# A change to a kernel

A Trainium2 kernel in raw Bass. Each change is traced through the code before it is run; then its result is given, and at the end why.

## The inputs

From the reference program:

~~~python
D_MODEL = 1024
BATCH = 1
SEQ = 256
DEPTH = 2
HEAD_DIM = 64
DSA_HEADS = 4
DSA_TOPK = 256
IDX_HEADS = 8
IDX_DIM = 32
FOX_HEADS = 6
NSA_HEADS = 6
NSA_KV_GROUPS = 2
NSA_HPG = NSA_HEADS // NSA_KV_GROUPS
NSA_CMP_LEN = 32
NSA_CMP_STRIDE = 16
NSA_SEL_BLOCK = 64
NSA_SEL_N = 16
NSA_WINDOW = 512
NSA_Q_BLOCK = 64
Q_BLOCK = 128
ROPE_THETA = 10000.0
LN_EPS = 1e-5
ALPHA = (2.0 * DEPTH) ** 0.25
BETA = (8.0 * DEPTH) ** -0.25
DSA_W = DSA_HEADS * HEAD_DIM
FOX_W = FOX_HEADS * HEAD_DIM
NSA_W = NSA_HEADS * HEAD_DIM
NSA_KV_W = NSA_KV_GROUPS * HEAD_DIM
MIX_W = DSA_W + FOX_W + NSA_W
IN_WIDTH = sum(w for _, w in IN_SPLITS)
MIX_WIDTH = D_MODEL
CONV_WIDTH = MIX_WIDTH // 2
CONV_GROUPS = 4
CONV_WIN = 31
DN_WIDTH = MIX_WIDTH - CONV_WIDTH
DN_HEADS = 4
DN_HEAD_DIM = DN_WIDTH // DN_HEADS
SHORT_CONV = 4
CHUNK = 64
D_FF_DENSE = 2816
N_EXPERTS = 8
TOP_K = 2
D_FF_EXPERT = 3584
N_DENSE = (DEPTH + 1) // 2
N_MOE = DEPTH // 2
DEEPNORM_ALPHA = (2 * DEPTH) ** 0.25
def setup_inputs(seed=0):
    out = dict(first_inputs(seed))
    for name, value in second_inputs(seed + 1).items():
        if name != "x":
            out[name + "_2"] = value
    return out
def setup_inputs(seed=0):
    import zlib
    import numpy as np
    out = dict(_drawn_inputs(seed))
    spreads = {}
    factors = {'b_ada': 8.0,
     'cmp_pe': 8.0,
     'ln_g': 2.718,
     'ln_b': 2.946,
     'conv_dw_b_2': 5.875,
     'conv_ln_g_2': 5.596,
     'conv_ln_b_2': 7.428,
     'out_norm_g_2': 8.0}
    for name, (base, spread) in spreads.items():
        noise = np.random.default_rng([zlib.crc32(name.encode()), seed]).standard_normal(out[name].shape)
        drawn = base * np.exp(spread * noise) if base else spread * noise
        out[name] = __import__('jax').numpy.asarray(drawn.astype(out[name].dtype))
    for name, factor in factors.items():
        out[name] = (out[name] * factor).astype(out[name].dtype)
    return out
~~~

## The kernel

This version passes the check below. Parts that the changes do not touch are left out, as marked.

~~~python
import math
from contextlib import ExitStack
import numpy as np
import concourse.bass as bass
from concourse import mybir
P = 128
D = 1024
T = 256
NT = T // P
KD = D // P
DEPTH = 2
HD = 64
# ... lines 13 to 39 left out
    for _n, _ in _names:
# ... lines 41 to 49 left out
NE = 8
D_FE = 3584
KE = D_FE // P
RING = 5
SLOT = KD * 512
# ... lines 55 to 64 stand in the diff
    parts, later = {}, {}
    parts["ident"] = (row == col).astype(np.float32)
    parts["causal"] = np.where(col <= row, 0.0, NEG).astype(np.float32)
# ... lines 68 to 71 left out
        half = dim // 2
# ... lines 73 to 103 left out
    at = {}
# ... lines 105 to 116 left out
        self.bank, self.fill, self.free_before, self.free_after = bank, fill, free_before, free_after
# ... lines 118 to 120 left out
    def add(self, name, bank, frees=1):
        self.fills[bank] += 1
        before = self.frees[bank]
# ... lines 124 to 142 left out
GATE_BY, NEXT_FROM, NEXT_BY = 7, 4, 16
MIX_COL = {"dsa": 0, "fox": 256, "cmp": 640, "win": 640, "slc": 640}
GATE_OF = {"cmp": 0, "slc": 1, "win": 2}
ROPES = [("iq", 2, P, IDX_DIM), ("ik", 1, IDX_DIM, IDX_DIM), ("dq", 2, P, HD), ("dk", 1, HD, HD),
# ... lines 147 to 153 left out
    def add(name, bank, frees=1):
# ... lines 155 to 186 left out
        for half in range(2):
# ... lines 188 to 202 left out
NFF = D_FF // FF_PART
NDOWN = -(-KF // 4)
def plan_mixer(jobs, m):
    def add(name, bank, frees=1):
# ... lines 207 to 235 left out
    def add(name, bank, frees=1):
# ... lines 237 to 245 left out
    def add(name, bank, frees=1):
# ... lines 247 to 254 left out
def build(nc, A, out_dram):
# ... lines 256 to 267 left out
    loads, load_at, loaded, counts = [], {}, {}, [0] * RING
# ... lines 269 to 308 left out
    with ctx:
        def sb(name, shape, dtype=fp32):
            return place[0].enter_context(nc.sbuf_tensor(name, shape, dtype))
        place = [ctx]
        semaphores = {}
        def S(name):
            if name not in semaphores:
                semaphores[name] = ctx.enter_context(nc.semaphore(name))
            return semaphores[name]
        shared = ExitStack()
        place[0] = shared
        ring = sb("ring", [P, RING, SLOT])
        uT = sb("uT", [P, KD, T])
        shared.close()
        place[0] = ctx
        ring_r = sb("ring_r", [P, RING, SLOT], fp32r)
# ... lines 325 to 333 left out
        items = sb("items", [P, 4 * NE + 1], mybir.dt.int32)
        first = ExitStack()
        place[0] = first
# ... lines 337 to 370 left out
        place[0] = second
# ... lines 372 to 408 left out
        place[0] = third
        ff_hi = sb("ff_hi", [P, 2, SLOT], fp32r)
        u_hi, u_lo = uT_r, sb("u_lo", [P, KD, T], fp32r)
        h_hi, h_lo = sb("h_hi", [P, KF, T], fp32r), sb("h_lo", [P, KF, T], fp32r)
        hs = sb("hs", [P, 2, 512])
        z3 = uT[:, :, :].rearrange("p k t -> p (k t)").rearrange("p (i n) -> p i n", i=NT)
# ... lines 415 to 424 stand in the diff
        pickT = sb("pickT", [P, NT, P])
        logits, best = sb("logits", [P, NT, NE]), sb("best", [P, NT, 8])
        best_at, best_f = sb("best_at", [P, NT, 8], mybir.dt.uint32), sb("best_f", [P, NT, 8])
        gates = sb("gates", [P, NT, 4])
        hot = sb("hot", [P, 2, NT, NE])
        chosen = sb("chosen", [P, NT, NE])
        places, comb = sb("places", [P, NT, 2 * NE]), sb("comb", [P, NT, 2 * NE])
        long = sb("long", [P, 4, NE])
        item_f = sb("item_f", [P, 4 * NE + 1])
        fourth.close()
        place[0] = ctx
        bank = [ctx.enter_context(nc.psum_tensor(f"bank{b}", [P, 512], fp32)) for b in range(8)]
        def C(name, n=P):
            a, b = CONST_AT[name]
            return (const2 if name in CONST2 else const)[0:n, a:b]
# ... lines 440 to 449 left out
        def weights(pe, name):
            n = load_at[name]
            pe.wait_ge(slot_loaded[n % RING], loaded[name])
# ... lines 453 to 476 stand in the diff
            count = [0]
            def link(ins):
                count[0] += 1
                ins.then_inc(sem, 1)
                eng.wait_ge(sem, count[0])
# ... lines 482 to 486 left out
        def _(sp):
            def slot_free(sp, name):
                what = name[-1]
                if what.startswith("down") and what != f"down{NDOWN - 1}":
                    sp.wait_ge(S("down_used"), int(what[4:]) + 1)
                else:
                    j = jobs[(*name[:-1], LAST_USE[what])]
                    sp.wait_ge(bank_full[j.bank], j.fill)
# ... lines 495 to 500 left out
            for l in range(DEPTH):
                sp.dma_start(rows[8 + 16 * l:24 + 16 * l, :],
                             A["b_ada"][l, 0:2 * D].rearrange("(k p) -> k p", p=P)).then_inc(S("rows_loaded"), 16)
# ... lines 504 to 511 left out
            for n, (name, k, width, src) in enumerate(loads):
# ... lines 513 to 519 left out
                if name[-1] == "nsa_vs":
# ... lines 521 to 523 left out
                    sp.dma_start(gate1p[:, :], A["b_ada"][l, 2 * D:3 * D].partition_broadcast(P)).then_inc(S("gate_bias"), 16)
                    norm_rows(sp, l, A["ln_g"][l], A["ln_b"][l])
                if name[-1] == "k":
# ... lines 527 to 535 left out
                    sp.dma_start(decay_in[:, 0, :], A["a_log_2"][m].partition_broadcast(P)).then_inc(S("mix_small"), 16)
                    sp.dma_start(decay_in[:, 1, :], A["dt_bias_2"][m].partition_broadcast(P)).then_inc(S("mix_small"), 16)
                    sp.dma_start(ong[:, :], A["out_norm_g_2"][m].partition_broadcast(P)).then_inc(S("mix_small"), 16)
# ... lines 539 to 568 stand in the diff
        @block.tensor
        def _(pe):
            mm = nc.tensor.matmul
            def at(name):
# ... lines 573 to 593 left out
            def rotate(l, name):
                n = ROPE_AT[name]
                _, tiles, r, dim = ROPES[n]
# ... lines 597 to 602 left out
            nc.tensor.transpose(bank[6][:, 0:40], rows[0:40, :], C("ident", 40)[:, 0:40]).then_inc(S("vecs_T"), 1)
            pe.wait_ge(S("small_loaded"), 48)
            nc.tensor.transpose(bank[5][0:HD, 0:P], perow[:, :], C("ident")).then_inc(S("pe_T"), 1)
# ... lines 606 to 617 left out
            for l in range(DEPTH):
# ... lines 619 to 716 left out
                def head_qk(kind, h):
# ... lines 718 to 723 left out
                    if kind == "cmp":
                        src = raw["nq01"][r, h // 2, :] if h < 4 else raw["nq2"][r, 0, :]
# ... lines 726 to 729 left out
                def scores(n):
# ... lines 731 to 744 left out
                    first = [True]
# ... lines 746 to 781 left out
                        last = nc.tensor.transpose(b[0:NHC, 0:P], p_sb[:, n % 2, 0:NHC], C("ident"))
                    else:
                        for c in range(len(heads) * keys // P):
                            last = nc.tensor.transpose(b[:, c * P:(c + 1) * P], p_sb[:, n % 2, c * P:(c + 1) * P], C("ident"))
# ... lines 786 to 825 left out
                            last = nc.tensor.transpose(b[:, kk * P:(kk + 1) * P], mix[:, i, k * P:(k + 1) * P], C("ident"))
# ... lines 827 to 855 left out
                    last = nc.tensor.transpose(b[:, h * P:(h + 1) * P], src(h), C("ident"))
# ... lines 857 to 880 left out
                nc.tensor.transpose(b[:, 0:n0], cvrow[0:n0, 0, :], C("ident", n0)[:, 0:n0])
                done(nc.tensor.transpose(b[:, P:P + n1], cvrow[0:n1, 1, :], C("ident", n1)[:, 0:n1]), j)
# ... lines 883 to 1015 left out
            def dense():
                J = lambda name: jobs["ffn", 0, name]
                transpose_x(("ffn", 0), DEPTH + 1)
                for n in range(NFF):
                    pe.wait_ge(S("ff_split"), 2 * n + 2)
                    hi, lo = ff_parts(n)
# ... lines 1022 to 1032 left out
                for n in range(NDOWN):
                    pe.wait_ge(S("ff_split"), 2 * (NFF + n) + 2)
                    hi, lo = ff_parts(NFF + n)
                    pe.wait_ge(S("h_ready"), min(2 * n + 2, NFF))
                    for kk in range(loads[load_at["ffn", 0, f"down{n}"]][1]):
                        k = 4 * n + kk
                        for i in range(NT):
                            for step, (a, w) in enumerate(((h_hi, hi), (h_hi, lo), (h_lo, hi))):
                                for c in range(2):
                                    last = mm(out[i, c][:, :], a[:, k, i * P:(i + 1) * P], w[:, kk, 512 * c:512 * c + 512],
                                              start=(k == 0 and step == 0), stop=(k == KF - 1 and step == 2))
                                    if k == KF - 1 and step == 2:
# ... lines 1045 to 1061 stand in the diff
                j = jobs["moe", 0, "logits"]
                b = take(pe, j)
                for i in range(NT):
                    for k in range(KD):
                        last = mm(b[:, NE * i:NE * i + NE], uT[:, k, i * P:(i + 1) * P], router_w[:, k, :],
# ... lines 1067 to 1071 left out
                mm(b[:, 0:NE], C("tri_lt"), chosen[:, 0, :], start=True, stop=True)
                for to, w in ((NE, "tri_lt"), (2 * NE, "ones")):
                    mm(b[:, to:to + NE], C("ones"), chosen[:, 0, :], start=True, stop=False)
                    last = mm(b[:, to:to + NE], C(w), chosen[:, 1, :], start=False, stop=True)
                done(last, j)
# ... lines 1077 to 1137 stand in the diff
            experts()
        @block.scalar
        def _(act):
            link = chain(act, S("act_chain"))
            go = nc.scalar.activation
            def free(ins, j):
                ins.then_inc(bank_free[j.bank], 1)
            def copy(out, in_, scale=1.0):
                return go(out, in_, ACT.Copy, scale=scale)
            def norm_scale(q):
                for i in range(NT):
                    act.wait_ge(S("var_ready"), NT * q + i + 1)
                    go(lnmv[:, i, 2:3], lnmv[:, i, 1:2], ACT.Sqrt).then_inc(S("std_ready"), 1)
            act.wait_ge(S("pe_T"), 1)
            for v in range(2):
                go(pe_sb[v * HD:(v + 1) * HD, :, :, :], bank[5][0:HD, 0:P], ACT.Copy).then_inc(S("pe_ready"), 1)
            for l in range(DEPTH):
# ... lines 1155 to 1181 left out
                go(ff[:, 1, :], ff[:, 2, :], ACT.Ln, bias=1.0).then_inc(S("log1p_ready"), 1)
# ... lines 1183 to 1206 left out
                go(ch[:, 0, :, :], filled(act, j)[0:HD, 0:60], ACT.Exp, scale=-1.0).then_inc(S("ch_exp"), 1)
# ... lines 1208 to 1215 left out
                for n, (kind, i, heads, keys) in enumerate(GROUPS):
                    if l + 1 < DEPTH and NEXT_FROM <= n < NEXT_BY:
                        at, of = n - NEXT_FROM, NEXT_BY - NEXT_FROM
                        for step in range(4 * KD * at // of, 4 * KD * (at + 1) // of):
                            k = step % KD
                            w = weights(act, (l + 1, f"ada{step // KD}"))
                            go(w[:, k, :], w[:, k, :], ACT.Copy, scale=vecs[:, k:k + 1]).then_inc(S("ada_scaled"), 1)
                    if n >= 2:
                        act.wait_ge(bank_full[jobs[l, f"T{n - 2}"].bank], jobs[l, f"T{n - 2}"].fill)
                    if kind == "cmp":
                        copied(act, jobs[l, f"S{n}"])
                        go(p_sb[:, n % 2, 0:NHC], cmp_s[:, i, :, :], ACT.Exp).then_inc(S("cmp_p_ready"), 1)
# ... lines 1228 to 1244 left out
            def mixer(m):
# ... lines 1246 to 1267 left out
                for n in range(6):
                    act.wait_ge(S("short_done"), 6 * m + n + 1)
                    part = qkv[:, 2 * n:2 * n + 2, :]
                    go(part, part, ACT.Silu).then_inc(S("qkv_silu"), 1)
                    if n < 4:
                        act.wait_ge(S("qkv_silu"), 6 * m + n + 1)
                        go(sq[:, 2 * n:2 * n + 2, :], part, ACT.Square).then_inc(S("squares"), 1)
# ... lines 1275 to 1279 left out
                go(sm["coef"][:, 1, 0:DH], sm["ncum"][:, 1, 0:DH], ACT.Exp).then_inc(S("coef_ready"), 1)
# ... lines 1281 to 1287 left out
                go(sm["norm"][:, :, :], sm["ss"][:, :, :], ACT.Sqrt).then_inc(S("norm_ready"), 1)
# ... lines 1289 to 1295 left out
                for s in range(1, LEVELS):
                    if s == 2:
                        for i in range(NT):
                            act.wait_ge(S("cvar_ready"), NT * m + i + 1)
                            go(cmv[:, i, 2:3], cmv[:, i, 1:2], ACT.Sqrt).then_inc(S("cstd_ready"), 1)
# ... lines 1301 to 1338 left out
            def dense():
                J = lambda name: jobs["ffn", 0, name]
                def split_hi(m):
                    w = weights(act, ("ffn", 0, FF[m]))
                    if m >= 2 and m - 2 < NFF:
                        act.wait_ge(bank_full[J(f"u{m - 2}").bank], J(f"u{m - 2}").fill)
                    elif m >= 2:
                        act.wait_ge(S("down_used"), m - 1 - NFF)
                    hi, _ = ff_parts(m)
                    k = hi.shape[1] // 2
                    for half in range(2):
                        copy(hi[:, half * k:(half + 1) * k, :], w[:, half * k:(half + 1) * k, :]).then_inc(S("ff_hi_ready"), 1)
# ... lines 1351 to 1354 left out
                for m in (1, 3):
                    j = J(f"xT{m}")
                    copy(u_hi[:, 2 * m:2 * m + 2, :], filled(act, j)[:, :]).then_inc(S("u_hi_ready"), 1)
                for n in range(NFF):
# ... lines 1359 to 1365 left out
                    copy(h_hi[:, 2 * n:2 * n + 2, :], hs[:, n % 2, :].rearrange("p (f t) -> p f t", f=2)).then_inc(S("h_hi_ready"), 1)
                for m in range(NFF + 2, NFF + NDOWN):
                    split_hi(m)
                norm_scale(DEPTH + 1)
            def experts():
                copy_xT(("moe", 0))
                act.wait_ge(S("gap_ready"), 1)
# ... lines 1373 to 1399 stand in the diff
            mixer(1)
            experts()
        @block.gpsimd
        def _(pool):
# ... lines 1404 to 1455 left out
            def dense():
                for m in range(NFF + NDOWN):
                    w = weights(pool, ("ffn", 0, FF[m]))
                    hi, lo = ff_parts(m)
                    k = hi.shape[1] // 2
                    for half in range(2):
                        part = slice(half * k, (half + 1) * k)
                        pool.wait_ge(S("ff_hi_ready"), 2 * m + half + 1)
                        nc.gpsimd.tensor_tensor(lo[:, part, :], w[:, part, :], hi[:, part, :].bitcast(fp32), ALU.subtract)\
                            .then_inc(S("ff_split"), 1)
# ... lines 1466 to 1477 stand in the diff
            tt, ts, stt = nc.vector.tensor_tensor, nc.vector.tensor_scalar, nc.vector.scalar_tensor_tensor
            def free(ins, j):
                ins.then_inc(bank_free[j.bank], 1)
            def rope(l, name):
                n = ROPE_AT[name]
                _, tiles, r, dim = ROPES[n]
# ... lines 1484 to 1503 left out
            def norm(q, i, z):
                link(nc.vector.bn_aggr(lnmv[:, i, 0:2], lnst[:, i, :, :]))
                ts(lnmv[:, i, 1:2], lnmv[:, i, 1:2], LN_EPS, None, ALU.add).then_inc(S("var_ready"), 1)
# ... lines 1507 to 1513 left out
            def residual(q, key, name, z):
                for i in range(NT):
                    for c in range(2):
                        j = jobs[(*key, f"{name}{i}{c}")]
                        b = filled(dve, j)
                        cs = slice(512 * c, 512 * c + 512)
# ... lines 1520 to 1529 left out
            def shift_scale(l, q):
                j = jobs[l, f"ada{q}"]
                b = filled(dve, j)
                part = slice(4 * q, 4 * q + 4)
# ... lines 1534 to 1549 left out
            for l in range(DEPTH):
# ... lines 1551 to 1569 left out
                nc.vector.tensor_tensor_scan(ff[:, 4, :], C("ones", FOX_HEADS)[:, 0:1].broadcast_to([FOX_HEADS, T]),
                                             ff[:, 3, :], 0.0, ALU.mult, ALU.subtract).then_inc(S("fox_ready"), 1)
# ... lines 1572 to 1726 left out
            def mixer(m):
# ... lines 1728 to 1756 left out
                def taps(n):
                    for t in range(taken[0], min(taken[0] + n, CONV_WIN)):
                        for f in range(3):
                            src, w = hpad[:, f, t:t + T], cvec[:, 0, 4 * t + f:4 * t + f + 1]
# ... lines 1761 to 1770 left out
                for n, name in enumerate(QKV):
                    for half in range(2):
                        copied(dve, J(f"{name}{2 * half}{2 * half + 1}"))
                        for t in range(SHORT):
                            for f in range(4 * n + 2 * half, 4 * n + 2 * half + 2):
                                w = 12 * t + QKV_CHUNK[name] + f - 4 * n
                                src, tap = qkvpad[:, f, t:t + T], cvec[:, 1, w:w + 1]
# ... lines 1778 to 1833 left out
                for s in range(1, LEVELS):
                    if s == 1:
                        for i in range(NT):
# ... lines 1837 to 1839 left out
                            ts(cmv[:, i, 1:2], cmv[:, i, 1:2], LN_EPS, None, ALU.add).then_inc(S("cvar_ready"), 1)
# ... lines 1841 to 1883 left out
            def dense():
                J = lambda name: jobs["ffn", 0, name]
                for m in range(4):
                    j = J(f"xT{m}")
                    b = filled(dve, j)[:, :].rearrange("p (k t) -> p k t", k=2)
                    part = slice(2 * m, 2 * m + 2)
# ... lines 1890 to 1894 left out
                for n in range(NFF):
# ... lines 1896 to 1900 left out
                    part = slice(2 * n, 2 * n + 2)
# ... lines 1902 to 1904 left out
            def experts():
# ... lines 1906 to 1919 left out
                tt(gates[:, :, 0], best[:, :, 1], best[:, :, 0], ALU.subtract).then_inc(S("gap_ready"), 1)
# ... lines 1921 to 1933 left out
                link(ts(places[:, :, NE:], places[:, :, 0:NE], -float(P), None, ALU.add))
                dve.wait_ge(S("silu_table"), 1)
                free(nc.vector.tensor_copy(long[:, 0, :], b[:, NT * NE:NT * NE + NE]), j)
                copied(dve, j)
                link(ts(long[:, 1, :], long[:, 0, :], float(P), None, ALU.is_gt))
# ... lines 1939 to 1945 stand in the diff
                link(ts(item_f[:, 3 * NE:4 * NE], long[:, 3, :], float(NE), 0.0, ALU.subtract, ALU.max))
                nc.vector.tensor_copy(items[:, :], item_f[:, :]).then_inc(S("items_ready"), 1)
                dve.wait_ge(S("items_ready"), 1)
                def pick_tokens(n):
                    c = dve.value_load(items[0:1, bass.ds(n, 1)], min_val=0, max_val=2 * NE - 1)
                    for i in range(NT):
                        ts(pick[:, i, :], C("iota"), places[:, i, bass.ds(c, 1)], None, ALU.is_equal)
# ... lines 1953 to 1999 stand in the diff
                    norm(NORMS - 1, i, total)
            mixer(0)
            dense()
# ... lines 2003 to 2010 left out
    arrays, A = {}, {}
# ... lines 2012 to 2014 left out
        A[name] = nc.dram_tensor(f"in_{name}_dram", a.shape, _mybir.dt.from_np(a.dtype), kind="ExternalInput").ap()
    for name, a in (("const", _CONST), ("const2", _CONST2)):
        arrays[f"in_{name}_dram"] = a
        A[name] = nc.dram_tensor(f"in_{name}_dram", a.shape, _mybir.dt.float32, kind="ExternalInput").ap()
# ... lines 2019 to 2026 left out
~~~

## The check

Each version is built for the chip and then run in the instruction-level simulator with its race detector on. The run must end, and the outputs must be finite and agree with the reference within bounds. A version can fail by a data race, a semaphore race, a deadlock, NaN or inf, wrong values, a read of memory that it has not written, or a refusal by the build. The simulator fills memory that was never written with NaN and refuses most reads of bytes that still belong to an earlier tile.

## Change 1, to the kernel above

~~~diff
--- before.py
+++ after.py
@@ -55,10 +55,22 @@
 FE_PART = 512
 NQ = D_FE // FE_PART
 PIECE = SLOT // 2
-NPIECE_UP = 4 * NQ
-NPIECE = NPIECE_UP + D_FE // 256
-MOE_RING = 7
+NPIECE = 6 * NQ
+RAWS, HIS = 14, 3
+HEAD, BODY_FROM = 10, RAWS
 FAR = 1e4
+def chunk_at(j):
+    return {-2: 0, -1: 4}.get(j, HEAD + 6 * j)
+def piece_of(s):
+    if s < 4:
+        return "gu"[s // 2], 0, 0, s % 2
+    j, r = (s - 4) // 6 - 1, (s - 4) % 6
+    if j % NQ == 5:
+        r = (r + 4) % 6
+    q = j + 2
+    if r < 4:
+        return "gu"[r // 2], q // NQ, q % NQ, r % 2
+    return "d", (q - 1) // NQ, (q - 1) % NQ, r % 2
 def constants():
     r = np.arange(P)
     row, col = r[:, None], r[None, :]
@@ -415,10 +427,17 @@
         third.close()
         fourth = ExitStack()
         place[0] = fourth
-        more_his = sb("more_his", [P, 2 * MOE_RING - 2 * RING, PIECE], fp32r)
+        raws = ExitStack()
+        place[0] = raws
+        more_raw = sb("more_raw", [P, RAWS - 2 * RING, PIECE])
+        raws.close()
+        place[0] = fourth
+        more_raw_r = sb("more_raw_r", [P, RAWS - 2 * RING, PIECE], fp32r)
+        his = sb("his", [P, HIS, PIECE], fp32r)
         xe_hi, xe_lo = sb("xe_hi", [P, KD, P], fp32r), sb("xe_lo", [P, KD, P], fp32r)
-        he_hi, he_lo = sb("he_hi", [P, KE, P], fp32r), sb("he_lo", [P, KE, P], fp32r)
-        hse, ht = (uT[:, 4 * n:4 * n + 4, :].rearrange("p k t -> p (k t)").rearrange("p (a f) -> p a f", a=2) for n in range(2))
+        he_hi, he_lo = sb("he_hi", [P, 4, P], fp32r), sb("he_lo", [P, 4, P], fp32r)
+        hse = uT[:, 0:4, :].rearrange("p k t -> p (k t)").rearrange("p (a f) -> p a f", a=2)
+        ht = uT[:, 4:6, :].rearrange("p k t -> p (k t)")
         ye = sb("ye", [P, D])
         total = sb("total", [P, NT, D])
         pick, pickc = sb("pick", [P, NT, P]), sb("pickc", [P, NT, P])
@@ -453,24 +472,25 @@
             _, k, width, _ = loads[n]
             return ring[:, n % RING, 0:k * width].rearrange("p (k n) -> p k n", k=k)
         first_ring = len(loads) % RING
-        piece_loaded = [S(f"piece_loaded{n}") for n in range(MOE_RING)]
+        piece_loaded = [S(f"piece_loaded{n}") for n in range(RAWS)]
         FF = [f"gu{n}" for n in range(NFF)] + [f"down{n}" for n in range(NDOWN)]
         def ff_parts(m):
             n = load_at["ffn", 0, FF[m]]
             _, k, width, _ = loads[n]
             return [a[:, 0:k * width].rearrange("p (k n) -> p k n", k=k) for a in (ff_hi[:, m % 2, :], ring_r[:, n % RING, :])]
-        def half_slot(memory, j, p):
+        def in_slot(s, memory, more):
+            j = s % RAWS
             if j < 2 * RING:
                 flat = memory[:, (first_ring + j // 2) % RING, j % 2 * PIECE:(j % 2 + 1) * PIECE]
             else:
-                flat = more_his[:, j - 2 * RING, :]
-            return flat.rearrange("p (k n) -> p k n", n=FE_PART if p < NPIECE_UP else D)
-        def piece_raw(p):
-            return half_slot(ring, p % MOE_RING, p)
-        def piece_lo(p):
-            return half_slot(ring_r, p % MOE_RING, p)
-        def piece_hi(p):
-            return half_slot(ring_r, MOE_RING + p % MOE_RING, p)
+                flat = more[:, j - 2 * RING, :]
+            return flat.rearrange("p (k n) -> p k n", n=D if piece_of(s)[0] == "d" else FE_PART)
+        def piece_raw(s):
+            return in_slot(s, ring, more_raw)
+        def piece_lo(s):
+            return in_slot(s, ring_r, more_raw_r)
+        def piece_hi(s):
+            return his[:, s % HIS, :].rearrange("p (k n) -> p k n", n=D if piece_of(s)[0] == "d" else FE_PART)
         def copied(eng, job):
             eng.wait_ge(bank_free[job.bank], job.free_after)
         def chain(eng, sem):
@@ -539,30 +559,32 @@
                     norm_rows(sp, q, A["ln_mix_g_2"][m], A["ln_mix_b_2"][m])
                 if name[-1] == "gu5":
                     norm_rows(sp, DEPTH + 1, A["ln_ffn_g_2"][0], A["ln_ffn_b_2"][0])
-            def load_piece(p, e):
-                if p < NPIECE_UP:
-                    q, side, half = p // 4, p % 4 // 2, p % 2
-                    src = A["moe_w_up_2" if side else "moe_w_gate_2"][0]
+            def load_piece(s, e):
+                what, _, q, half = piece_of(s)
+                if what == "d":
+                    r = 512 * q + 256 * half
+                    src = A["moe_w_down_2"][0][e, r:r + 256, :]
+                else:
+                    src = A["moe_w_up_2" if what == "u" else "moe_w_gate_2"][0]
                     src = src[e, 512 * half:512 * half + 512, q * FE_PART:(q + 1) * FE_PART]
-                else:
-                    r = (p - NPIECE_UP) * 256
-                    src = A["moe_w_down_2"][0][e, r:r + 256, :]
-                sp.dma_start(piece_raw(p), src.rearrange("o (k p) n -> p (o k) n", p=P)).then_inc(piece_loaded[p % MOE_RING], 16)
-            for p in range(NPIECE):
-                if p < MOE_RING:
-                    slot_free(sp, loads[len(loads) - RING + p // 2][0])
-                else:
-                    sp.wait_ge(S("piece_used"), p - MOE_RING + 1)
-                load_piece(p, bass.ds(0, 1))
-                if p == MOE_RING - 1:
+                sp.dma_start(piece_raw(s), src.rearrange("o (k p) n -> p (o k) n", p=P)).then_inc(piece_loaded[s % RAWS], 16)
+            for s in range(RAWS):
+                if s < 2 * RING:
+                    slot_free(sp, loads[len(loads) - RING + s // 2][0])
+                elif s == 2 * RING:
                     norm_rows(sp, NORMS - 1, A["ln_ffn_g_2"][1], A["ln_ffn_b_2"][1])
+                load_piece(s, bass.ds(0, 1))
             sp.wait_ge(S("items_ready"), 1)
-            nitems = sp.value_load(items[0:1, 4 * NE:4 * NE + 1], min_val=NE, max_val=2 * NE - 1)
-            with sp.Fori(1, nitems) as n:
-                e = sp.value_load(items[0:1, bass.ds(n + 2 * NE, 1)], min_val=0, max_val=NE - 1)
-                for p in range(NPIECE):
-                    sp.wait_ge(S("piece_used"), n * NPIECE + (p - MOE_RING + 1))
-                    load_piece(p, bass.ds(e, 1))
+            more = sp.value_load(items[0:1, 4 * NE:4 * NE + 1], min_val=NE - 1, max_val=2 * NE - 2)
+            with sp.Fori(0, more) as n:
+                e = [sp.value_load(items[0:1, bass.ds(n + (2 * NE + after), 1)], min_val=0, max_val=NE - 1) for after in range(2)]
+                for s in range(RAWS, RAWS + NPIECE):
+                    sp.wait_ge(S("piece_used"), n * NPIECE + (s - RAWS + 1))
+                    load_piece(s, bass.ds(e[piece_of(s)[1]], 1))
+            e = sp.value_load(items[0:1, bass.ds(more + 2 * NE, 1)], min_val=0, max_val=NE - 1)
+            for s in range(RAWS, HEAD + 32):
+                sp.wait_ge(S("piece_used"), more * NPIECE + (s - RAWS + 1))
+                load_piece(s, bass.ds(e, 1))
             sp.wait_ge(S("x_ready"), NT * NORMS)
             sp.dma_start(out_dram[0].rearrange("(i p) d -> p i d", p=P), x[:, :, :]).then_inc(S("stored"), 16)
             sp.wait_ge(S("stored"), 16)
@@ -1045,17 +1067,81 @@
                                         done(last, J(f"d{i}{c}"))
                     if n < NDOWN - 1:
                         last.then_inc(S("down_used"), 1)
-            def gather():
+            def gather(half):
+                for f in range(4):
+                    for i in range(NT):
+                        last = mm(bank[5 - half][:, f * P:(f + 1) * P], x[:, i, (4 * half + f) * P:(4 * half + f + 1) * P],
+                                  pick[:, i, :], start=(i == 0), stop=(i == NT - 1))
+                last.then_inc(S("gathered"), 1)
+            def turn_picks():
+                for i in range(NT):
+                    last = nc.tensor.transpose(bank[5][:, i * P:(i + 1) * P], pickc[:, i, :], C("ident"))
+                last.then_inc(S("picks_full"), 1)
+            def turn_hidden(g):
+                pe.wait_ge(S("hidden"), g + 1)
+                for f in range(4):
+                    last = nc.tensor.transpose(bank[4][:, f * P:(f + 1) * P], ht[:, f * P:(f + 1) * P], C("ident"))
+                last.then_inc(S("hidden_turned"), 1)
+            def scatter(n, at, b):
+                mm(bank[b][:, :], pickT[:, at // 2, :], ye[:, 512 * (at % 2):512 * (at % 2) + 512], start=True, stop=True)\
+                    .then_inc(S("scattered"), 1)
+            def up_pieces(n, s0, b):
                 for half in range(2):
-                    for f in range(4):
-                        for i in range(NT):
-                            last = mm(bank[4 + half][:, f * P:(f + 1) * P], x[:, i, (4 * half + f) * P:(4 * half + f + 1) * P],
-                                      pick[:, i, :], start=(i == 0), stop=(i == NT - 1))
-                    last.then_inc(S("gathered"), 1)
-            def turn_picks():
-                for i in range(NT):
-                    last = nc.tensor.transpose(bank[6][:, i * P:(i + 1) * P], pickc[:, i, :], C("ident"))
-                last.then_inc(S("picks_full"), 1)
+                    s = s0 + half
+                    pe.wait_ge(S("lo_ready"), n * NPIECE + (s + 1))
+                    hi, lo = piece_hi(s), piece_lo(s)
+                    for kk in range(4):
+                        k = 4 * half + kk
+                        mm(bank[b][:, :], xe_hi[:, k, :], hi[:, kk, :], start=(k == 0), stop=False)
+                        mm(bank[b][:, :], xe_hi[:, k, :], lo[:, kk, :], start=False, stop=False)
+                        last = mm(bank[b][:, :], xe_lo[:, k, :], hi[:, kk, :], start=False, stop=(k == KD - 1))
+                    last.then_inc(S("piece_used"), 1)
+            def down_pieces(n, g, s0):
+                pe.wait_ge(S("he_ready"), g + 1)
+                for half in range(2):
+                    s = s0 + half
+                    q = piece_of(s)[2]
+                    pe.wait_ge(S("lo_ready"), n * NPIECE + (s + 1))
+                    hi, lo = piece_hi(s), piece_lo(s)
+                    for kk in range(2):
+                        k = 2 * half + kk
+                        for a, w in ((he_hi, hi), (he_hi, lo), (he_lo, hi)):
+                            for c in range(2):
+                                last = mm(bank[6 + c][:, :], a[:, k, :], w[:, kk, 512 * c:512 * c + 512],
+                                          start=(q == 0 and k == 0 and a is he_hi and w is hi),
+                                          stop=(q == NQ - 1 and k == 3 and a is he_lo))
+                    last.then_inc(S("piece_used"), 1)
+            def chunk(n, j):
+                s0, q, g = chunk_at(j), (j + 2) % NQ, n * NQ + (j + 2)
+                b = 2 * (q % 2)
+                if j == 0:
+                    pe.wait_ge(S("acc_added"), n * 4 + 4)
+                if j == 5:
+                    turn_hidden(g - 1)
+                    pe.wait_ge(S("picks_copied"), n + 1)
+                    pe.wait_ge(S("picked"), n + 2)
+                    gather(0)
+                    pe.wait_ge(S("he_ready"), g)
+                    gather(1)
+                    down_pieces(n, g - 1, s0)
+                    s0 += 2
+                if q == 0:
+                    pe.wait_ge(S("xe_ready"), n * 2 + (4 if j == 5 else 2))
+                up_pieces(n, s0, b)
+                if j > -2 and j != 5:
+                    turn_hidden(g - 1)
+                if j == 0:
+                    turn_picks()
+                if j == 6:
+                    pe.wait_ge(S("ye_copied"), n + 1)
+                    for at, to in enumerate((5, 0, 1)):
+                        scatter(n, at, to)
+                up_pieces(n, s0 + 2, b + 1)
+                if j == 6:
+                    pe.wait_ge(S("acc_added"), n * 4 + 5)
+                    scatter(n, 3, 5)
+                if j > -2 and j != 5:
+                    down_pieces(n, g - 1, s0 + 4)
             def experts():
                 transpose_x(("moe", 0), NORMS - 1)
                 pe.wait_ge(S("router_loaded"), 16)
@@ -1077,61 +1163,23 @@
                 copied(pe, jobs["moe", 0, "logits"])
                 copied(pe, j)
                 pe.wait_ge(S("picked"), 1)
-                gather()
-                turn_picks()
+                gather(0)
+                gather(1)
                 pe.wait_ge(S("items_ready"), 1)
-                nitems = pe.value_load(items[0:1, 4 * NE:4 * NE + 1], min_val=NE, max_val=2 * NE - 1)
-                def turn_hidden(n, q):
-                    pe.wait_ge(S("hidden"), n * NQ + (q + 1))
-                    if q >= 2:
-                        pe.wait_ge(S("he_ready"), n * NQ + (q - 1))
-                    for f in range(4):
-                        last = nc.tensor.transpose(bank[4 + q % 2][:, f * P:(f + 1) * P], ht[:, q % 2, f * P:(f + 1) * P], C("ident"))
-                    last.then_inc(S("hidden_turned"), 1)
-                def split_ready(n, p):
-                    pe.wait_ge(S("lo_odd" if p % 2 else "lo_even"), n * (NPIECE // 2) + (p // 2 + 1))
-                    return piece_hi(p), piece_lo(p)
-                with pe.Fori(0, nitems) as n:
-                    pe.wait_ge(S("xe_ready"), n * 2 + 2)
-                    for q in range(NQ):
-                        if q < 2:
-                            pe.wait_ge(S("acc_added"), n * 4 + (2 * q + 2))
-                        else:
-                            pe.wait_ge(S("hidden"), n * NQ + (q - 1))
-                        for side in range(2):
-                            b = bank[2 * (q % 2) + side]
-                            for half in range(2):
-                                hi, lo = split_ready(n, 4 * q + 2 * side + half)
-                                for kk in range(4):
-                                    k = 4 * half + kk
-                                    mm(b[:, :], xe_hi[:, k, :], hi[:, kk, :], start=(k == 0), stop=False)
-                                    mm(b[:, :], xe_hi[:, k, :], lo[:, kk, :], start=False, stop=False)
-                                    last = mm(b[:, :], xe_lo[:, k, :], hi[:, kk, :], start=False, stop=(k == KD - 1))
-                                last.then_inc(S("piece_used"), 1)
-                        if q:
-                            turn_hidden(n, q - 1)
-                    pe.wait_ge(S("picks_copied"), n + 1)
-                    for r in range(2 * NQ):
-                        hi, lo = split_ready(n, NPIECE_UP + r)
-                        if r % 2 == 0:
-                            pe.wait_ge(S("he_ready"), n * NQ + (r // 2 + 1))
-                        for kk in range(2):
-                            k = 2 * r + kk
-                            for a, w in ((he_hi, hi), (he_hi, lo), (he_lo, hi)):
-                                for c in range(2):
-                                    last = mm(bank[6 + c][:, :], a[:, k, :], w[:, kk, 512 * c:512 * c + 512],
-                                              start=(k == 0 and a is he_hi and w is hi), stop=(k == KE - 1 and a is he_lo))
-                        last.then_inc(S("piece_used"), 1)
-                        if r == 3:
-                            turn_hidden(n, NQ - 1)
-                    pe.wait_ge(S("picked"), n + 2)
-                    gather()
-                    pe.wait_ge(S("ye_copied"), n + 1)
-                    for i in range(NT):
-                        for c in range(2):
-                            mm(bank[2 * i + c][:, :], pickT[:, i, :], ye[:, 512 * c:512 * c + 512], start=True, stop=True)\
-                                .then_inc(S("scattered"), 1)
-                    turn_picks()
+                more = pe.value_load(items[0:1, 4 * NE:4 * NE + 1], min_val=NE - 1, max_val=2 * NE - 2)
+                chunk(0, -2)
+                chunk(0, -1)
+                with pe.Fori(0, more) as n:
+                    for j in range(NQ):
+                        chunk(n, j)
+                n = more
+                for j in range(5):
+                    chunk(n, j)
+                turn_hidden(n * NQ + 6)
+                down_pieces(n, n * NQ + 6, chunk_at(5))
+                pe.wait_ge(S("ye_copied"), n + 1)
+                for at in range(4):
+                    scatter(n, at, at)
             mixer(0)
             dense()
             mixer(1)
@@ -1373,27 +1421,60 @@
                 go(gates[:, :, 1], gates[:, :, 0], ACT.Exp).then_inc(S("gap_exp"), 1)
                 go(long[:, 0, 0:1], gates[:, 0, 0:1], ACT.Silu).then_inc(S("silu_table"), 1)
                 act.wait_ge(S("items_ready"), 1)
-                nitems = act.value_load(items[0:1, 4 * NE:4 * NE + 1], min_val=NE, max_val=2 * NE - 1)
+                more = act.value_load(items[0:1, 4 * NE:4 * NE + 1], min_val=NE - 1, max_val=2 * NE - 2)
                 act.wait_ge(S("x_ready"), NT * (NORMS - 1))
-                with act.Fori(0, nitems) as n:
-                    for p in range(NPIECE):
-                        act.wait_ge(piece_loaded[p % MOE_RING], n * (16 * NPIECE // MOE_RING) + 16 * (p // MOE_RING + 1))
-                        copy(piece_hi(p), piece_raw(p)).then_inc(S("hi_ready"), 1)
-                        if p == 2:
-                            act.wait_ge(S("picks_full"), n + 1)
-                            copy(pickT[:, :, :], bank[6][:, 0:NT * P].rearrange("p (i s) -> p i s", i=NT)).then_inc(S("picks_copied"), 1)
-                        q = (p - 4) // 4
-                        if p % 4 == 0 and 0 <= q < NQ:
-                            act.wait_ge(S("piece_used"), n * NPIECE + (4 * q + 2))
-                            go(hse[:, q % 2, :], bank[2 * (q % 2)][:, :], ACT.Silu).then_inc(S("gate_silu"), 1)
-                        q = (p - 10) // 4
-                        if p % 4 == 2 and 0 <= q < NQ:
-                            act.wait_ge(S("hidden_turned"), n * NQ + (q + 1))
-                            copy(he_hi[:, 4 * q:4 * q + 4, :], bank[4 + q % 2][:, :].rearrange("p (f s) -> p f s", f=4))\
-                                .then_inc(S("he_hi_ready"), 1)
-                    act.wait_ge(S("piece_used"), n * NPIECE + NPIECE)
+                def split_hi(n, s, first=False):
+                    act.wait_ge(piece_loaded[s % RAWS], n * (16 * NPIECE // RAWS) + 16 * (s // RAWS + 1))
+                    if not (first and s < HIS):
+                        act.wait_ge(S("piece_used"), n * NPIECE + (s - HIS + 1))
+                    copy(piece_hi(s), piece_raw(s)).then_inc(S("hi_ready"), 1)
+                def gathered_hi(m):
+                    for half in range(2):
+                        act.wait_ge(S("gathered"), m * 2 + (half + 1))
+                        copy(xe_hi[:, 4 * half:4 * half + 4, :], bank[5 - half][:, :].rearrange("p (f s) -> p f s", f=4))\
+                            .then_inc(S("xe_hi_ready"), 1)
+                def hidden_hi(g):
+                    act.wait_ge(S("hidden_turned"), g + 1)
+                    copy(he_hi[:, :, :], bank[4][:, :].rearrange("p (f s) -> p f s", f=4)).then_inc(S("he_hi_ready"), 1)
+                def gate_silu(n, j):
+                    q = (j + 2) % NQ
+                    act.wait_ge(S("piece_used"), n * NPIECE + (chunk_at(j) + (4 if j == 5 else 2)))
+                    go(hse[:, q % 2, :], bank[2 * (q % 2)][:, :], ACT.Silu).then_inc(S("gate_silu"), 1)
+                def copy_out(n):
+                    act.wait_ge(S("piece_used"), n * NPIECE + (chunk_at(5) + 2))
                     copy(ye[:, 0:512], bank[6][:, :])
                     copy(ye[:, 512:D], bank[7][:, :]).then_inc(S("ye_copied"), 1)
+                def chunk(n, j):
+                    s0, g = chunk_at(j), n * NQ + (j + 2)
+                    for r in range(4 if j == -2 else 6):
+                        split_hi(n, s0 + r, first=j < 0)
+                        if j == -2 and r == 2:
+                            gathered_hi(0)
+                        if j > -2 and r == (1 if j == 5 else 3):
+                            hidden_hi(g - 1)
+                        if j == 5 and r == 1:
+                            gathered_hi(n + 1)
+                        if j == 5 and r == 4:
+                            copy_out(n)
+                        if r == {-2: 3, 5: 5}.get(j, 4):
+                            gate_silu(n, j)
+                        if j == 0 and r == 5:
+                            act.wait_ge(S("picks_full"), n + 1)
+                            copy(pickT[:, :, :], bank[5][:, 0:NT * P].rearrange("p (i s) -> p i s", i=NT)).then_inc(S("picks_copied"), 1)
+                chunk(0, -2)
+                chunk(0, -1)
+                with act.Fori(0, more) as n:
+                    for j in range(NQ):
+                        chunk(n, j)
+                n = more
+                for j in range(5):
+                    chunk(n, j)
+                for r in range(2):
+                    split_hi(n, chunk_at(5) + r)
+                hidden_hi(n * NQ + 6)
+                act.wait_ge(S("piece_used"), n * NPIECE + NPIECE)
+                copy(ye[:, 0:512], bank[6][:, :])
+                copy(ye[:, 512:D], bank[7][:, :]).then_inc(S("ye_copied"), 1)
                 norm_scale(NORMS - 1)
             mixer(0)
             dense()
@@ -1466,12 +1547,6 @@
             mixer(0)
             dense()
             mixer(1)
-            pool.wait_ge(S("items_ready"), 1)
-            nitems = pool.value_load(items[0:1, 4 * NE:4 * NE + 1], min_val=NE, max_val=2 * NE - 1)
-            with pool.Fori(0, nitems) as n:
-                for p in range(0, NPIECE, 2):
-                    pool.wait_ge(S("hi_ready"), n * NPIECE + (p + 1))
-                    nc.gpsimd.tensor_tensor(piece_lo(p), piece_raw(p), piece_hi(p).bitcast(fp32), ALU.subtract).then_inc(S("lo_even"), 1)
         @block.vector
         def _(dve):
             link = chain(dve, S("dve_chain"))
@@ -1939,7 +2014,7 @@
                 link(tt(long[:, 2, :], long[:, 1, :], C("iota")[:, NE:2 * NE], ALU.mult))
                 link(nc.vector.max(out=long[:, 3, :], in_=long[:, 2, :]))
                 link(nc.vector.tensor_reduce(out=item_f[:, 4 * NE:4 * NE + 1], in_=long[:, 1, :], axis=AX, op=ALU.add))
-                link(ts(item_f[:, 4 * NE:4 * NE + 1], item_f[:, 4 * NE:4 * NE + 1], float(NE), None, ALU.add))
+                link(ts(item_f[:, 4 * NE:4 * NE + 1], item_f[:, 4 * NE:4 * NE + 1], float(NE - 1), None, ALU.add))
                 nc.vector.tensor_copy(item_f[:, 0:NE], C("iota")[:, 0:NE])
                 nc.vector.tensor_copy(item_f[:, NE:2 * NE], long[:, 3, :])
                 nc.vector.tensor_copy(item_f[:, 2 * NE:3 * NE], C("iota")[:, 0:NE])
@@ -1953,47 +2028,71 @@
                         last = ts(pickc[:, i, :], C("iota"), places[:, i, bass.ds(c, 1)], comb[:, i, bass.ds(c, 1)],
                                   ALU.is_equal, ALU.mult)
                     last.then_inc(S("picked"), 1)
-                def evacuate(count):
+                def split_lo(n, s):
+                    dve.wait_ge(S("hi_ready"), n * NPIECE + (s + 1))
+                    tt(piece_lo(s), piece_raw(s), piece_hi(s).bitcast(fp32), ALU.subtract).then_inc(S("lo_ready"), 1)
+                def gathered_lo(m):
                     for half in range(2):
-                        dve.wait_ge(S("gathered"), count * 2 + (half + 1))
-                        b = bank[4 + half][:, :].rearrange("p (f s) -> p f s", f=4)
+                        dve.wait_ge(S("xe_hi_ready"), m * 2 + (half + 1))
+                        b = bank[5 - half][:, :].rearrange("p (f s) -> p f s", f=4)
                         hi, lo = xe_hi[:, 4 * half:4 * half + 4, :], xe_lo[:, 4 * half:4 * half + 4, :]
-                        nc.vector.tensor_copy(hi, b).then_inc(S("xe_hi_ready"), 1)
-                        dve.wait_ge(S("xe_hi_ready"), count * 2 + (half + 1))
                         tt(lo, b, hi.bitcast(fp32), ALU.subtract).then_inc(S("xe_ready"), 1)
+                def gated(n, g, j):
+                    q = (j + 2) % NQ
+                    dve.wait_ge(S("gate_silu"), g + 1)
+                    dve.wait_ge(S("piece_used"), n * NPIECE + (chunk_at(j) + (6 if j == 5 else 4)))
+                    tt(ht[:, :], bank[2 * (q % 2) + 1][:, :], hse[:, q % 2, :], ALU.mult).then_inc(S("hidden"), 1)
+                def hidden_lo(g):
+                    dve.wait_ge(S("he_hi_ready"), g + 1)
+                    tt(he_lo[:, :, :], bank[4][:, :].rearrange("p (f s) -> p f s", f=4), he_hi[:, :, :].bitcast(fp32), ALU.subtract)\
+                        .then_inc(S("he_ready"), 1)
+                def add_out(n, at, b):
+                    part = total[:, at // 2, 512 * (at % 2):512 * (at % 2) + 512]
+                    dve.wait_ge(S("scattered"), n * 4 + (at + 1))
+                    dve.wait_ge(S("acc_added"), n * 4 + (at + 1))
+                    tt(part, part, bank[b][:, :], ALU.add).then_inc(S("acc_added"), 1)
+                def chunk(n, j, last_item=False):
+                    s0, g = chunk_at(j), n * NQ + (j + 2)
+                    for r in range(4 if j == -2 else 6):
+                        split_lo(n, s0 + r)
+                        if j == -2 and r == 1:
+                            gathered_lo(0)
+                        if j > -2 and r == (1 if j == 6 else 0):
+                            gated(n, g - 1, j - 1)
+                        if j > -2 and r == (1 if j == 5 else 3):
+                            hidden_lo(g - 1)
+                        if j == 5 and r == 1:
+                            gathered_lo(n + 1)
+                        if j == 1 and r == 2 and not last_item:
+                            dve.wait_ge(S("picks_full"), n + 1)
+                            pick_tokens(n + 1)
+                        if j == 6 and r == 4:
+                            for at, b in enumerate((5, 0, 1)):
+                                add_out(n, at, b)
+                        if j == 6 and r == 5:
+                            add_out(n, 3, 5)
                 pick_tokens(0)
+                more = dve.value_load(items[0:1, 4 * NE:4 * NE + 1], min_val=NE - 1, max_val=2 * NE - 2)
+                chunk(0, -2)
+                chunk(0, -1)
                 for i in range(NT):
                     for c in range(2):
                         cs = slice(512 * c, 512 * c + 512)
                         ts(total[:, i, cs], x[:, i, cs], ALPHA, None, ALU.mult).then_inc(S("acc_added"), 1)
-                evacuate(0)
-                nitems = dve.value_load(items[0:1, 4 * NE:4 * NE + 1], min_val=NE, max_val=2 * NE - 1)
-                with dve.Fori(0, nitems) as n:
-                    for p in range(1, NPIECE, 2):
-                        dve.wait_ge(S("hi_ready"), n * NPIECE + (p + 1))
-                        tt(piece_lo(p), piece_raw(p), piece_hi(p).bitcast(fp32), ALU.subtract).then_inc(S("lo_odd"), 1)
-                        if p == 3:
-                            dve.wait_ge(S("picks_full"), n + 1)
-                            pick_tokens(n + 1)
-                        q = (p - 5) // 4
-                        if p % 4 == 1 and 0 <= q < NQ:
-                            dve.wait_ge(S("gate_silu"), n * NQ + (q + 1))
-                            dve.wait_ge(S("piece_used"), n * NPIECE + (4 * q + 4))
-                            tt(ht[:, q % 2, :], bank[2 * (q % 2) + 1][:, :], hse[:, q % 2, :], ALU.mult).then_inc(S("hidden"), 1)
-                        q = (p - 11) // 4
-                        if p % 4 == 3 and 0 <= q < NQ:
-                            dve.wait_ge(S("he_hi_ready"), n * NQ + (q + 1))
-                            part = slice(4 * q, 4 * q + 4)
-                            tt(he_lo[:, part, :], bank[4 + q % 2][:, :].rearrange("p (f s) -> p f s", f=4),
-                               he_hi[:, part, :].bitcast(fp32), ALU.subtract).then_inc(S("he_ready"), 1)
-                    evacuate(n + 1)
-                    for i in range(NT):
-                        for c in range(2):
-                            b, cs = 2 * i + c, slice(512 * c, 512 * c + 512)
-                            dve.wait_ge(S("scattered"), n * 4 + (b + 1))
-                            dve.wait_ge(S("acc_added"), n * 4 + (b + 1))
-                            tt(total[:, i, cs], total[:, i, cs], bank[b][:, :], ALU.add).then_inc(S("acc_added"), 1)
-                dve.wait_ge(S("acc_added"), nitems * 4 + 4)
+                with dve.Fori(0, more) as n:
+                    for j in range(NQ):
+                        chunk(n, j)
+                n = more
+                for j in range(5):
+                    chunk(n, j, last_item=True)
+                s, g = chunk_at(5), n * NQ + 6
+                split_lo(n, s)
+                gated(n, g, 4)
+                split_lo(n, s + 1)
+                hidden_lo(g)
+                for at in range(4):
+                    add_out(n, at, at)
+                dve.wait_ge(S("acc_added"), n * 4 + 8)
                 for i in range(NT):
                     for c in range(2):
                         half_stats(i, c, total)
~~~

### Trace

1. Hunks in order.
- Constants: `NPIECE = 6 * NQ` = 42 (NQ = 7), `RAWS, HIS = 14, 3`, `HEAD = 10`, `chunk_at`, `piece_of`.
- Memory: `more_raw` and `more_raw_r` alias 4 slots; `his` has 3; `he_hi`/`he_lo` shrink to 4 rows; `hse` lies in uT rows 0-3, `ht` in rows 4-5.
- Slot helpers: 14 `piece_loaded` semaphores, `in_slot`.
- SP: 14 prefetches, a loop of 42 loads over `more` trips, a tail.
- PE: `chunk`, banks 0-3 up, 4 hidden, 5/4 gather, 6/7 down, 5/0/1 scatter.
- ACT: splits hi, evacuates gathers, copies ye. Pool: its loop is removed.
- DVE: all lo splits, `lo_ready`; the count becomes NE-1+long.

2. Piece order. s=0..3 gives g,g,u,u of q=0. s=4..9: j=-1, q=1; r<4 gives g/u of q=1, r=4,5 gives d, q=0. Chunk j=0 starts at 10: q=2, d q=1. j=4: s=34..39, q=6, d q=5. j=5: s=40..45, and `(s-4)//6-1` = 5, so r is rotated: r=0→4 (d, (6)//7=0, q 6), r=1→5, r=2→0 (g, next item, q 0). j=6: s=46..51, q=8 → next item, q 1; d: (7)//7=1, q 0. This agrees with PE, which does `down_pieces` first at j=5. `bass.ds(e[piece_of(s)[1]], 1)` covers s=14..55. At s=52..55, j=7, `j % NQ` = 0: q=9 → item index 1, q 2, g/u. This agrees with body s=10..13 of the next trip. Slots: 52%14 = 10 = 10%14, and 42%14 = 0, so slots are periodic.

3. Load counts. Slot of s has `n*(16*42//14)` = 48n plus 16*(s//14+1). s=14 waits 32: prefetch plus one. s=51 waits 16*4 = 64; slot 9: prefetch s=9, 23, 37, 51: 64. Next trip s=10 waits 48+16 = 64, slot 10: loads 10, 24, 38, 52: 64. Matches. Tail loads s=14..41, `HEAD + 32` = 42, as the tail consumes 10..41. Each slot reload waits `piece_used >= n*42 + s-13`, hence piece s-14 is consumed before the refill. DMA increments are 16 on a semaphore of which one load is in flight, since the next load needs the prior consumed. It closes.

4. Is each raw read finished before lo overwrites it? `piece_lo` is in place over `piece_raw`; DVE waits `hi_ready`, ACT's read being finished. An fp32 write in place at equal offsets is elementwise. `hi_ready` count: n*42+s+1; preamble 10 pieces, then 42 a trip from s=10: piece s of trip n is number 42n+s+1. Matches. `lo_ready` and `piece_used` count likewise. `his[s%3]`: 42%3 = 0, and ACT waits `piece_used >= s-2`, so piece s-3 is done on PE, and DVE's read of it precedes PE's use through `lo_ready`.

5. Indices into items. Width 33: [NE), [8:16) long, [16:24) iota, [24:32) long expert, [32] count. nitems = 8+k; more = 7+k. Load reads n+16 and n+17, up to more+16 <= 14+16 = 30 for bound 14. `e[1]` at n=more-1: index more+16. The tail uses `more+16`. The last item has index more, correct. The range [NE-1, 2NE-2] = [7,14]: for T=256 and top-2 there are 512 assignments over 8 experts, each at most 256; long ones exceed 128, at most 3. In range.

6. Gather banks. `gather(half)` uses bank 5-half: 5 first, 4 second. Both readers use `bank[5 - half]`. Preamble: banks 4 and 5 after waiting logits and j jobs copied. Old `gather` used 4 and 5 too, after the same waits. `mm` groups per f over i with start at i=0: different columns of one bank, each group closed before the next; the Trainium skill's PSUM page says the cleared bits lose no data. Good.

7. Is bank 4 free at j=5? `turn_hidden(g-1)` writes bank 4 after `hidden >= g`. The earlier user of bank 4 is hidden g-2, read by ACT and DVE; `down_pieces(g-2)` earlier on PE waited `he_ready >= g-1`. PE passed that in chunk 4. In chunk j: `turn_hidden(g-1)` sits before `down_pieces(n, g-1)`, and chunk j-1's `down_pieces(g-2)` precedes. Then `gather(1)` waits `he_ready >= g`, so hidden g-1 is read. At j=6, `turn_hidden(g-1)` overwrites gathered bank 4 after `xe_ready` n*2+4 was waited at j=5 before up_pieces. At j=-1, `xe_ready >= 2` was waited at j=-2. Closed.

8. Bank 5: preamble gather(0), read before `xe_ready` 2; `turn_picks` at j=0 writes bank 5. In trip n, the j=0 wait is `acc_added >= n*4+4`, with initial 4, so all four scatters of trip n-1 are added, including bank 5. `turn_picks` reads pickc; written by `pick_tokens(n)` before `picked` n+1: PE waited that at j=5 of the previous trip (`picked >= n+2`). At j=5, gather(0) overwrites bank 5 after `picks_copied >= n+1`. Then j=6 scatter at=0 to bank 5 follows the `xe_ready` wait at j=5. Scatter 3 to bank 5 waits `acc_added >= 4n+5`, the first add. It closes.

9. Banks 0/1 at j=6. q=1, so b=2: up_pieces use banks 2 and 3. Scatters use 5, 0, 1. Banks 0/1 held q=0 of j=5. Bank 0's reader is ACT `gate_silu(n,5)` and bank 1's reader is DVE `gated(n, g-1, 5)` issued at j=6, r=1. Does PE wait for that before scattering to bank 1? At j=6, `turn_hidden(g-1)` waits `hidden >= g`, g-1 being the q=0 product. That precedes scatter. So both reads are done. For the next chunk j=0 (q=2, b=0) the wait `acc_added` 4(n+1)+4 covers banks 0, 1 and 5.

10. Up banks otherwise: chunk j writes bank b, last used in chunk j-2, whose product `hidden` PE waited in chunk j-1 (`turn_hidden(g-1)` there). Chunk 5 writes banks 0/1 (q=0), last written at chunk 4 (q=6, b=0)! q=6 and q=0 are both even, so the same pair. At j=5 `turn_hidden(g-1)` with g-1 the q=6 product runs first and waits `hidden >= g`. Ordered. Chunk 6 (q=1) uses banks 2/3 last used by q=5, waited in chunk 4. `hse[:, q%2]`: `gate_silu` at j=5 writes hse[0], read by gated of q=6, also hse[0]. ACT must wait on it: at r=5, `gate_silu` first waits `piece_used >= s0+4`, which PE emits after `hidden >= g`. Ordered.

11. `ht` single: DVE writes hidden g after PE turned g-1? DVE's `gated(n, g-1, j-1)` in chunk j follows `hidden_lo(g-2)` in chunk j-1, which waited `he_hi_ready`, behind `hidden_turned`. Closed. `he_hi` rewritten: `hidden_hi(g-1)` must follow PE's down of g-2. It waits `hidden_turned >= g`, PE turning after down g-2 in order; the TensorE page says matmuls complete in program order. `he_lo` follows that.

12. xe at j=5: ACT `gathered_hi(n+1)` overwrites xe_hi used by chunk 4's up pieces; `gathered >= ...` is posted later by PE. xe_lo follows `xe_hi_ready`. Is `xe_hi_ready` a count m*2+half+1 with ACT alone? Yes. `gathered(1)` needs `he_ready >= g`: DVE `hidden_lo(g-1)` at r=1, before `gathered_lo`. ACT: hidden_hi at r=1 needs `hidden_turned`, before gather. No cycle: DVE at r=0 does split_lo(40), then gated(q=6), needing chunk 4's pieces through s=37, then split 41.

13. his depth and cycles. ACT at j=5, r=3 (s=43) needs `piece_used` 41, s=40's down piece: after he_ready, DVE r=1. ACT at r=1 passes `gathered_hi`, where PE gathers before down pieces; needs `picked >= n+2`, DVE at j=1. Fine. General j: ACT r=3 (s0+3) waits s0 consumed; r=3 `hidden_hi(g-1)` waits PE's turn after up pieces s0, s0+1: lo of those. DVE `gated` at r=0 needs silu g-1 and `piece_used` chunk_at(j-1)+4. PE consumes s0+2 next. ACT r=4 waits s0+1 consumed, then gate_silu `s0+2`. ACT at r=5 waits s0+2 consumed; PE needs lo s0+2, available. At j=6: PE before s0+2 waits `ye_copied >= n+1`; ACT copy_out in chunk 5 waits `piece_used` s0+2. DVE add_out at r=4 after split_lo(s0+4); PE needs lo s0+2, s0+3 before scatter 3, which waits the first add: DVE split s0+4 needs hi s0+4, which needs s0+1 consumed. Done. PE then completes scatter 3; DVE r=5 needs hi s0+5, needing s0+2 consumed, true. No cycle.

14. j=0, r=5: ACT waits `picks_full`, posted by PE after up_pieces(s0). DVE gated at j=6, r=1 needs the gate_silu of j=5. j=1, r=2 pick_tokens(n+1) overwrites pick; gather of item n done earlier, and pickc is read before `picks_full`. pickT overwritten at j=0 r=5: earlier scatters precede PE's j=0 after `acc_added`. ye is rewritten after PE's scatters completed the same way.

15. Same-engine hazard for copy_out: two copies, only the second posts `ye_copied`. ScalarE completes FIFO per the skill's engine-queue line; the old code had the same pair. Its read of banks 6/7 against PE at j=6 `down_pieces(n,g-1)` start: after `ye_copied`. In the tail the reads follow `piece_used` n*42+42, and scatters go to 0-3 after ye_copied. Bank 2/3 last product q=5 and 0/1 q=6 waited by turn_hidden. `add_out` in the tail: `acc_added` final n*4+8 with n=more: 4+4*more+4. Correct. First `add_out` waits 4n+1, initial 4, for at=0 in trip 0: the count is already 4, but needs the partial of at=0 only. For n=0, at=3 waits 4, all four initial. Partial order: trip n adds `at` waits 4n+at+1, satisfied by the previous trip's same part.

16. New overlay: `more_raw` prefetch at s=10..13 writes the fourth arena without a further `slot_free`. Who last used those bytes? The third arena (`ff_hi`, `u_lo`, `h_hi`) belongs to dense, and `second` to mixer(1). If arenas overlay one another from the same base, mixer(1)'s tensors lie there. The old `more_his` was written by ACT after `x_ready >= NT*(NORMS-1)`. SP now issues loads 10-13 after the slot 8/9 `slot_free` on the last ring load and `norm_rows(sp, NORMS - 1, ...)`. That last ring load is the mixer's last weight, whose last use is a projection matmul reading `uT` for its left operand.

17. `LAST_USE` and the mixer's final load are in left-out lines, as is what `norm_rows` waits for. If the final load is the mixer's output projection, `bank_full` at its last fill orders PE's reads. The other engines fed those matmuls, so nearly all mixer tensors would be dead then; the residual after it writes x. norm_rows must reuse ln rows, so it presumably waits the previous norm, which is after the mixer's residual: its placement at s == 2*RING, just before the loads into `more_raw`, does that. Open only through hidden lines.

18. hse/ht in uT: in use by the router's `uT`, up to the logits matmul; ACT's first gate_silu follows PE's matmuls. Each fits: rows 0-3 are 1024 columns = 2x512; rows 4-5 are 512. z3 aliases uT for norms. Space: removed more_his 4x8 KiB, he 2x(28-4)x512 B = 24 KiB; added 4+3 slots = 56 KiB against 32+24 = 56. So equal.

19. Register `n = more` used in `wait_ge` sums, `n * NPIECE + ...`, outside the loop uses the value from value_load, as `nitems * 4 + 4` did. Item `pick_tokens` reads index n+1 up to more: within 2*NE. Preamble DVE: `chunk(0,-2)` calls split_lo(0) before gathered_lo; ACT split 3 at j=-2 waits piece 0 used, needing xe_ready: gathered_hi at r=2, gathered_lo at r=1. No cycle.

20. Weighing: every counted semaphore, bank and slot closes. The riskiest access is the early DMA into `more_raw` over the mixer's arena, closed only if `norm_rows` or `slot_free` waits late enough; both are partly unseen. The forecast is a pass, with a race as the runner-up.

Verdict before the run: it passes the check (chance of passing: 73 in 100).

### Result

The version passed the check. It also gave the right result on a Trainium2 chip.

## Why change 1 passed

A near version was refused by the build:

~~~text
negative_wait: it waits on a semaphore against a negative constant, or a register that may be negative, for which a chip waits for ever: leave such a wait out: ['Activation_tmp_8211', 'Activation_tmp_8216', 'Activation_tmp_8221', 'Activation_tmp_8226', 'Activation_tmp_8231', 'Activation_tmp_8237', 'Activation_tmp_8241', 'Activation_tmp_8244', 'Activation_tmp
~~~

From that version to this one (the hunks that bear on the fault; 5 others are left out):

~~~diff
--- before.py
+++ after.py
@@ -576,13 +576,13 @@
                 load_piece(s, bass.ds(0, 1))
             sp.wait_ge(S("items_ready"), 1)
-            nitems = sp.value_load(items[0:1, 4 * NE:4 * NE + 1], min_val=NE, max_val=2 * NE - 1)
-            with sp.Fori(0, nitems - 1) as n:
+            more = sp.value_load(items[0:1, 4 * NE:4 * NE + 1], min_val=NE - 1, max_val=2 * NE - 2)
+            with sp.Fori(0, more) as n:
                 e = [sp.value_load(items[0:1, bass.ds(n + (2 * NE + after), 1)], min_val=0, max_val=NE - 1) for after in range(2)]
                 for s in range(RAWS, RAWS + NPIECE):
                     sp.wait_ge(S("piece_used"), n * NPIECE + (s - RAWS + 1))
                     load_piece(s, bass.ds(e[piece_of(s)[1]], 1))
-            e = sp.value_load(items[0:1, bass.ds(nitems + (2 * NE - 1), 1)], min_val=0, max_val=NE - 1)
+            e = sp.value_load(items[0:1, bass.ds(more + 2 * NE, 1)], min_val=0, max_val=NE - 1)
             for s in range(RAWS, HEAD + 32):
-                sp.wait_ge(S("piece_used"), nitems * NPIECE + (s - RAWS + 1 - NPIECE))
+                sp.wait_ge(S("piece_used"), more * NPIECE + (s - RAWS + 1))
                 load_piece(s, bass.ds(e, 1))
             sp.wait_ge(S("x_ready"), NT * NORMS)
@@ -1422,5 +1422,5 @@
                 go(long[:, 0, 0:1], gates[:, 0, 0:1], ACT.Silu).then_inc(S("silu_table"), 1)
                 act.wait_ge(S("items_ready"), 1)
-                nitems = act.value_load(items[0:1, 4 * NE:4 * NE + 1], min_val=NE, max_val=2 * NE - 1)
+                more = act.value_load(items[0:1, 4 * NE:4 * NE + 1], min_val=NE - 1, max_val=2 * NE - 2)
                 act.wait_ge(S("x_ready"), NT * (NORMS - 1))
                 def split_hi(n, s, first=False):
@@ -1464,8 +1464,8 @@
                 chunk(0, -2)
                 chunk(0, -1)
-                with act.Fori(0, nitems - 1) as n:
+                with act.Fori(0, more) as n:
                     for j in range(NQ):
                         chunk(n, j)
-                n = nitems - 1
+                n = more
                 for j in range(5):
                     chunk(n, j)
@@ -2015,5 +2015,5 @@
                 link(nc.vector.max(out=long[:, 3, :], in_=long[:, 2, :]))
                 link(nc.vector.tensor_reduce(out=item_f[:, 4 * NE:4 * NE + 1], in_=long[:, 1, :], axis=AX, op=ALU.add))
-                link(ts(item_f[:, 4 * NE:4 * NE + 1], item_f[:, 4 * NE:4 * NE + 1], float(NE), None, ALU.add))
+                link(ts(item_f[:, 4 * NE:4 * NE + 1], item_f[:, 4 * NE:4 * NE + 1], float(NE - 1), None, ALU.add))
                 nc.vector.tensor_copy(item_f[:, 0:NE], C("iota")[:, 0:NE])
                 nc.vector.tensor_copy(item_f[:, NE:2 * NE], long[:, 3, :])
~~~

The place that could most easily have broken is a register-held wait target in the tail, after the loop. `n = more` keeps it right. `more` is loaded with `min_val=NE - 1`, so it is at least 7, and the constants added to it stay positive. The first tail `split_hi` on ACT has s = 10: `n * NPIECE + (s - HIS + 1)` is `more * 42 + 8`, at least 302. SP's first tail wait is `more * NPIECE + 1`.

The near version loaded `nitems` and set `n = nitems - 1`. The same ACT wait was then `(nitems - 1) * 42 + 8`, or `nitems * 42 - 34`. SP added a negative constant outright: in `nitems * NPIECE + (s - RAWS + 1 - NPIECE)` the part in brackets is -41 at s = 14.

With `nitems` at least 8, the ACT target is still 302, so the real value is not negative. The builder nevertheless refused it as "a register that may be negative". Likely it loses the lower bound through the subtraction. The message lists only `Activation_tmp` names in its visible part, and not their source lines. The rule comes from the message.

The change makes DVE store the count already reduced, with `float(NE - 1)`, so no engine computes `nitems - 1`.

The trace in hindsight. The forecast was right. The count, bank and slot steps (3, 4, 7 to 13) hold when recounted. Step 15 goes further than its source in "ScalarE completes FIFO per the skill's engine-queue line": the skill's PSUM page says the queues are strict FIFO and gives no completion order there. Step 19 accepted `n = more` because it works "as `nitems * 4 + 4` did", without testing the sign of the wait targets, which is where the near version was refused; the bound 7 and the positive constants close it. Steps 16 and 17 rested on left-out lines and a guess about `norm_rows`; the passing check and chip run show no fault from that early load, though the unseen wait remains unnamed.

To carry over. When a loop's last trip is peeled off and its waits use a register, check that each target is provably non-negative from the bounds of the `value_load`, and that the constants added to the register come out positive when taken together. Storing the already reduced count kept these targets provable here.
